# Adaptive-norm projection, pooling and SSD step with Strassen-style matrix products

A Trainium2 kernel in Tile, and a series of changes to it. Each change is traced through the code, then its result is given.

`first()` loads the rows of x, scales each by its reciprocal root mean square and turns them on the TensorEngine into the `tf` tiles. `c_turn` fills `scT` with the transposed Silu of `c9`; `ada_mm` and `ada_end` make the shifts and scales in `md`, and `h_make` splits the modulated rows into high and low parts `hh_` and `hl_`. Most input projections run as pairs of column blocks through a Strassen scheme, with weights split the same way, and pooling and convolution units follow from the list handed to `run_units`. Intermediates such as `gate_d` and `dts_d` go through DRAM tiles, while SBUF and PSUM tiles share slots by tag. The framework derives the semaphore waits from overlapping accesses, and `in_line` also chains the instructions of `first()` on each engine in traced order.

## The inputs

The reference program's inputs, by name, type and shape:

~~~text
x_prompt: float32 [1, 1024, 1024]
x_sample: float32 [8, 8, 1024]
state_pool: float32 [1, 8, 15, 512]
state_conv: float32 [1, 8, 3, 3072]
state_ssm: float32 [1, 8, 32, 64, 128]
c_prompt: float32 [1, 1024]
c_sample: float32 [8, 1024]
w_ada: float32 [1, 1024, 3072]
b_ada: float32 [1, 3072]
norm_g: float32 [1, 1024]
w_in: float32 [1, 1024, 8224]
conv_w: float32 [1, 4, 3072]
conv_b: float32 [1, 3072]
dt_bias: float32 [1, 32]
a_log: float32 [1, 32]
d_skip: float32 [1, 32]
ssm_norm_g: float32 [1, 2048]
pool_w: float32 [1, 4, 128, 128]
pool_scale: float32 [1, 512]
w_pool_out: float32 [1, 512, 1024]
w_ssm_out: float32 [1, 2048, 1024]
w_o: float32 [1, 1024, 1024]
final_g: float32 [1024]
~~~

## The kernel

This version passes the check below. Parts that the changes do not touch are left out, as marked.

~~~python
from contextlib import ExitStack
import concourse.bass as bass
import concourse.tile as tile
from concourse import mybir
from concourse.masks import make_identity
from concourse._compat import with_exitstack
F32 = mybir.dt.float32
F32R = mybir.dt.float32r
AF = mybir.ActivationFunctionType
ALU = mybir.AluOpType
PSUM = bass.MemoryType.PSUM
DRAM = bass.MemoryType.DRAM
PRI = 0
PRIO = 2000
PW = (1,)
RAW = 3
TCKW = dict(schedule_with_timeline_sim=True)
P = 128
D = 1024
KT = D // P
SEQ = 1024
NB = 8
NS = 64
T = SEQ + NS
DI = 2048
NH = 32
NG = 4
DP = 512
DX = 3072
CH = 128
NC = SEQ // CH
EPS = 1e-6
C_UP, C_ZP, C_Z, C_X, C_DT, C_G = 0, 512, 1024, 3072, 6144, 6176
XG = (2, 5, 9)
BLK = tuple((a * 128, min(b * 128, 1088) - a * 128) for a, b in zip((0,) + XG, XG))
GB = ((0, 384), (384, 352), (736, 352))
WINS = (2, 4, 8, 16)
HF, SB = T // 2, T // 4
FAR = 1e30
@with_exitstack
def tile_pool_ssd_step(
# ... lines 42 to 46 left out
):
    nc = tc.nc
    uid = [0]
    def nm(s):
        uid[0] += 1
        return f"{s}_{uid[0]}"
    cp = ctx.enter_context(tc.tile_pool(name="cp", bufs=1))
    wp = ctx.enter_context(tc.tile_pool(name="wp", bufs=3))
    sm = ctx.enter_context(tc.tile_pool(name="sm", bufs=2))
    dr = ctx.enter_context(tc.tile_pool(name="dr", bufs=1, space=DRAM))
    psA = ctx.enter_context(tc.tile_pool(name="psA", bufs=3, space=PSUM))
    psB = ctx.enter_context(tc.tile_pool(name="psB", bufs=5, space=PSUM))
    kept = []
    def open_(name, bufs, side="left"):
        cm = tc.tile_pool(name=name, bufs=bufs, side=side, reuse_waits="tile")
        kept.append(cm)
        return cm.__enter__()
    def close(n=1):
        for _ in range(n):
            kept.pop().__exit__(None, None, None)
# ... lines 67 to 69 left out
    right = tc.tile_pool(name="tf", bufs=1, side="right", reuse_waits="tile")
    tfp = right.__enter__()
    def G(shape=(P, T), dt=F32):
        return hp.tile(list(shape), dt, tag="G", name=nm("G"), bufs=8)
    def R(shape=(P, T), dt=F32):
        return hs.tile(list(shape), dt, tag="R", name=nm("R"), bufs=3)
    def Y4(pool, dt=F32R):
        return pool.tile([P, 4, T], dt, tag="Y", name=nm("Y"), bufs=2)
    def PB():
        return psB.tile([P, 512], F32, tag="ps", name=nm("ps"))
    def PA():
        return psA.tile([P, 512], F32, tag="mm", name=nm("mm"))
    def const(shape, name, dt=F32):
        return cp.tile(shape, dt, tag=name, name=name)
    load = nc.sync.dma_start
    store_ = nc.scalar.dma_start
    mm = nc.tensor.matmul
    act = nc.scalar.activation
    V = nc.vector
    ident = const([P, P], "ident")
    make_identity(nc, ident)
    blk = const([NS, NB], "blk")
    nc.gpsimd.memset(blk, 1.0)
    nc.gpsimd.affine_select(blk, blk, [[-8, NB]], ALU.is_ge, 0.0, base=0, channel_multiplier=1)
    nc.gpsimd.affine_select(blk, blk, [[8, NB]], ALU.is_ge, 0.0, base=7, channel_multiplier=-1)
    ones = const([P, P], "ones")
    nc.gpsimd.memset(ones, 1.0)
    eps = const([P, 1], "eps")
    nc.gpsimd.memset(eps, EPS)
    rc = const([P, 15], "rc")
    for t in range(15):
        nc.gpsimd.memset(rc[:, t:t + 1], 1.0 / (t + 1))
    c9 = R([NB + 1, D])
    store_(c9[0:1, :], c_prompt)
    store_(c9[1:NB + 1, :], c_sample)
    act(rc[:, 0:1], eps, AF.Silu)
    nc.gpsimd.memset(rc[:, 0:1], 1.0)
    vb = sm.tile([44, P], F32, tag="stc", name="vb", bufs=4)
    store_(vb[0:16, :], b_ada[0, 0:2048].rearrange("(m p) -> m p", p=P))
    store_(vb[16:24, :], norm_g[0].rearrange("(m p) -> m p", p=P))
    store_(vb[24:40, :], ssm_norm_g[0].rearrange("(m p) -> m p", p=P))
    store_(vb[40:44, :], pool_scale[0].rearrange("(m p) -> m p", p=P))
    scT = const([P, KT, 32], "scT")
    nc.gpsimd.memset(scT, 0.0)
    vT = const([P, 44], "vT")
    pscl = vT[:, 40:44]
    def c_turn():
        act(c9, c9, AF.Silu)
        ps = PB()
        for k in range(KT):
            nc.tensor.transpose(ps[:, k * 9:k * 9 + 9], c9[:, k * P:(k + 1) * P], ident[:9, :9])
        V.tensor_copy(scT[:, :, 0:9], ps[:, :72].rearrange("p (k b) -> p k b", b=9))
    def v_turn():
        ps = PB()
        nc.tensor.transpose(ps[:, :44], vb, ident[:44, :44])
        V.tensor_copy(vT, ps[:, :44])
        V.tensor_scalar(vT[:, 8:16], vT[:, 8:16], 1.0, None, ALU.add)
    def split(raw, kept=None, ncols=P, eng=None):
        hi = wp.tile([P, 4, P], F32R, tag="whi", name=nm("whi"), bufs=4)
        lo = wp.tile([P, 4, P], F32R, tag="wlo", name=nm("wlo"), bufs=4)
        ins = act(hi[:, :, :ncols], raw[:, :, :ncols], AF.Copy)
        if kept is not None:
            kept.append(ins.ins)
        (eng or nc.gpsimd).tensor_tensor(lo[:, :, :ncols], raw[:, :, :ncols], hi[:, :, :ncols].bitcast(F32), ALU.subtract)
        return hi, lo
    def raw_(shape=(P, 4, P)):
        return pa.tile(list(shape), F32, tag="raw", name=nm("raw"), bufs=RAW)
# ... lines 137 to 144 left out
    def wcols(c0):
        return lambda: prep(w_in[0, :, c0:c0 + P], KT)
    xr = []
    xbig = [Y4(hs, F32), Y4(hs, F32)]
    ss = const([P, 9], "ss")
    rs = const([P, 9], "rs")
    hh_ = [None] * KT
    hl_ = [None] * KT
    def x_load(i):
        n = P if i < 8 else NS
        xt = R([P, D]) if i == 8 else xbig[i // 4][:, i % 4, :D]
        load(xt[:n], x_prompt[0, i * P:(i + 1) * P, :] if i < 8 else x_sample.rearrange("b t d -> (b t) d"))
        xr.append((xt, n))
    def x_square(i, eng):
        xt, n = xr[i]
        sqj = pa.tile([P, D], F32, tag="rawA", name=nm("sqj"), bufs=3)
        if eng is V:
            V.scalar_tensor_tensor(sqj[:n], xt[:n], 1.0, xt[:n], ALU.mult, ALU.mult, accum_out=ss[:n, i:i + 1])
        else:
            act(sqj[:n], xt[:n], AF.Square, accum_out=ss[:n, i:i + 1])
    def x_root(a, b):
        n = xr[a][1]
        act(rs[:n, a:b], ss[:n, a:b], AF.Sqrt, bias=eps[:n], scale=1.0 / D)
    def x_unit(a, b):
        n = xr[a][1]
        V.reciprocal(rs[:n, a:b], rs[:n, a:b])
        for i in range(a, b):
            (nc.gpsimd if i in (5, 6) else V).tensor_scalar(xr[i][0][:n], xr[i][0][:n], rs[:n, i:i + 1], None, ALU.mult)
    tf = [None] * KT
    def x_turn(g3, k, eng=None):
        if g3 == 0:
            tf[k] = tfp.tile([P, T], F32, tag="tf", name=nm("tf"), bufs=8)
        px = PB()
        c = 0
        for i in range((0, *XG)[g3], XG[g3]):
            xt, n = xr[i]
            nc.tensor.transpose(px[:, c:c + n], xt[:n, k * P:(k + 1) * P], ident[:n, :n])
            c += n
        o = BLK[g3][0]
        if eng is not V and k % 2:
            act(tf[k][:, o:o + c], px[:, :c], AF.Copy)
        else:
            V.tensor_copy(tf[k][:, o:o + c], px[:, :c])
    pm, wraw = [None] * 2, {}
    wbig = [Y4(hp, F32), Y4(hp, F32)]
    md = const([P, 16, 9], "md")
    def ada_load(part, k):
        w = wbig[k // 4][:, k % 4, :D] if part == 0 else G((P, D))
        wraw[part, k] = w.rearrange("p (s c) -> p s c", s=2)
        load(wraw[part, k], w_ada[0, k * P:(k + 1) * P, 0:2 * D].rearrange("p (s h c) -> p s h c", s=2, h=2)[:, :, part])
    def ada_mm(part, k):
        if k == 0:
            pm[part] = PB()
        for j in range(4):
            mm(pm[part][32 * j:32 * j + 32, :256], scT[:, k, :], wraw[part, k][:, j // 2, j % 2 * 256:j % 2 * 256 + 256],
               start=(k == 0), stop=(k == KT - 1))
    def ada_end(part):
        mr = pa.tile([P, 256], F32, tag="rawA", name=nm("mr"), bufs=3)
        act(mr, pm[part][:, :256], AF.Copy)
        ps = PB()
        for i in range(2):
            nc.tensor.transpose(ps[:, i * P:(i + 1) * P], mr[:, i * P:(i + 1) * P], ident)
        pv = ps[:, :256].rearrange("p (i j b) -> p j i b", i=2, j=4)
        for s in (1, 0):
            m4 = slice(8 * s + 4 * part, 8 * s + 4 * part + 4)
            V.tensor_tensor(md[:, m4].rearrange("p (j i) b -> p j i b", i=2), pv[:, 2 * s:2 * s + 2, :, 0:9],
                            vT[:, m4].rearrange("p (j i) -> p j i", i=2).unsqueeze(3).to_broadcast([P, 2, 2, 9]), ALU.add)
            if s:
                V.tensor_tensor(md[:, m4], md[:, m4],
                                vT[:, 16 + 4 * part:20 + 4 * part].unsqueeze(2).to_broadcast([P, 4, 9]), ALU.mult)
# ... lines 215 to 219 left out
    def h_make(g3, ks):
        o, w = BLK[g3]
        e = min(o + w, SEQ) - o
        def low(k):
            V.tensor_tensor(hl_[k][:, o:o + w], tf[k][:, o:o + w], hh_[k][:, o:o + w].bitcast(F32), ALU.subtract)
        for k in ks:
            if hh_[k] is None:
                hh_[k], hl_[k] = h_tile(k, 0), h_tile(k, 1)
            t = tf[k][:, o:o + w]
            hi = hh_[k][:, o:o + w]
            sc, sh = md[:, 8 + k], md[:, k]
            if e == w:
                act(hi, t, AF.Identity, scale=sc[:, 0:1], bias=sh[:, 0:1])
            if k % 2:
                act(t[:, :e], t[:, :e], AF.Identity, scale=sc[:, 0:1], bias=sh[:, 0:1])
            else:
                V.tensor_scalar(t[:, :e], t[:, :e], sc[:, 0:1], sh[:, 0:1], ALU.mult, ALU.add)
            if e < w:
                ts_ = t[:, e:w].rearrange("p (b i) -> p b i", i=8)
                V.tensor_tensor(ts_, ts_, sc[:, 1:9].unsqueeze(2).to_broadcast([P, NB, 8]), ALU.mult)
                V.tensor_tensor(ts_, ts_, sh[:, 1:9].unsqueeze(2).to_broadcast([P, NB, 8]), ALU.add)
                act(hi, t, AF.Copy)
            if k > ks[0]:
                low(k - 1)
        low(ks[-1])
    line = [0, {}]
    def in_line(engines, begin=False):
        traced = nc.cur_bb.bb.instructions
        for i in traced[len(traced) if begin else line[0]:]:
            if i.engine in engines:
                if i.engine in line[1]:
                    tc.add_manual_dep(i, line[1][i.engine], mybir.DependencyInfo(
                        mybir.DependencyClass.NoSync, mybir.DependencyReason.DATA), reason="in_line")
                line[1][i.engine] = i.name
        line[0] = len(traced)
    def gemm(w, rh, rl, nk, done, blocks=GB):
        for _ in gemm_(w, rh, rl, nk, done, blocks):
            pass
    def gemm_(w, rh, rl, nk, done, blocks=GB):
        for o, n in blocks:
            ps = PA()
# ... lines 261 to 271 left out
    cvT = pa.tile([P, 120], F32, tag="cvT", name="cvT")
    def late_loads():
        va = sm.tile([120, P], F32, tag="stc", name="va", bufs=4)
# ... lines 275 to 278 left out
        dk = sm.tile([16, 2], F32, tag="rsm", name="dk")
        load(dk, d_skip[0].rearrange("(m h) -> m h", h=2))
        yield
        dx = sm.tile([16, 2, 64], F32, tag="stc", name="dx", bufs=4)
# ... lines 283 to 288 left out
    def dram(name, shape, dt=F32):
        return dr.tile(list(shape), dt, tag=name, name=name)
# ... lines 291 to 300 left out
    def behind(engine, n=0):
        of = (i for i in reversed(nc.cur_bb.bb.instructions) if i.engine == engine)
        for _ in range(n):
            next(of)
        return tc.issue_after(next(of))
    def splits():
        jobs = [(w_pool_out[0, :, m * P:(m + 1) * P], None, wp_d[m]) for m in range(8)]
        jobs += [(w_ssm_out[0, g * 512:(g + 1) * 512, m * P:(m + 1) * P], 24 + 4 * g, ws_d[g][m])
                 for g in range(NG) for m in range(8)]
        raws, made = {}, [0]
        def paced():
            return highs[min(made[0] + 3, len(highs) - 1)]
        def begin(n):
            raws[n] = gas[0].tile([P, 4, P], F32, tag="pw", name=nm("pw"), bufs=2)
            with tc.issue_after(paced()):
                store_(raws[n], jobs[n][0].rearrange("(k p) c -> p k c", p=P))
        def halve(n):
            raw, gain = raws[n], jobs[n][1]
            hi = gas[0].tile([P, 4, P], F32R, tag="ph", name=nm("ph"), bufs=1)
            with tc.issue_after(paced()):
                if gain is not None:
                    for k in range(4):
                        act(raw[:, k], raw[:, k], AF.Copy, scale=vT[:, gain + k:gain + k + 1])
                act(hi, raw, AF.Copy)
                store_(jobs[n][2][:, 0], hi.bitcast(F32))
            nc.gpsimd.tensor_tensor(raw.bitcast(F32R), raw, hi.bitcast(F32), ALU.subtract)
        def end(n):
            with behind(mybir.EngineType.SP):
                load(jobs[n][2][:, 1], raws.pop(n))
        at = {}
        for n in range(len(jobs)):
            for f, step in ((end, 5), (begin, 0), (halve, 3)):
                at.setdefault(n * 17 // 5 + step, []).append((f, n))
        for t in range(max(at) + 1):
            made[0] += 1
            for f, n in sorted(at.get(t, ()), key=lambda x: x[1]):
                f(n)
            yield
    def wtiles():
        return [wp.tile([P, 4, P], F32R, tag=t, name=nm(t), bufs=4) for t in ("whi", "wlo")]
    def ready(d):
        def ws():
            with tc.high_priority(PRI):
                hi, lo = wtiles()
                load(hi.bitcast(F32), d[:, 0])
                load(lo.bitcast(F32), d[:, 1])
            return [(hi, lo)]
        return ws
    S2, S1, S3 = [None] * 4, [None] * 4, [None] * 4
    def a_part(i, j):
        sl = lambda s: slice(HF * i + SB * s, HF * i + SB * s + SB)
        return lambda k, s: (hh_[4 * j + k][:, sl(s)], hl_[4 * j + k][:, sl(s)])
    def s_part(lst):
        return lambda k, s: (lst[k][:, 0, SB * s:SB * s + SB], lst[k][:, 1, SB * s:SB * s + SB])
    def s4_part(k, s):
        sl = slice(HF + SB * s, HF + SB * s + SB)
        return hh_[k][:, sl], hl_[k][:, sl]
    def combine():
        L_, R_ = slice(0, HF), slice(HF, T)
        big = []
        def parts(src, hi, lo):
            act(hi, src, AF.Copy)
            V.tensor_tensor(lo, src, hi.bitcast(F32), ALU.subtract)
        def room(lst, k):
            if lst is S1:
                lst[k] = (hs.tile([P, 2, HF], F32R, tag="sq", name="S1", bufs=1) if k == 3 else R((P, 2, HF), F32R))
            else:
                if k == 0:
                    big.append(Y4(hs).rearrange("p k (j n) -> p k j n", j=2))
                lst[k] = big[-1][:, k]
        def part(lst, k, src):
            room(lst, k)
            parts(src, lst[k][:, 0], lst[k][:, 1])
        def low(k):
            V.tensor_tensor(S2[k][:, 1], tf[k][:, L_], S2[k][:, 0].bitcast(F32), ALU.subtract)
        for k in range(4):
            a, b = tf[k], tf[k + 4]
            room(S2, k)
            V.tensor_tensor(b[:, R_], a[:, R_], b[:, R_], ALU.add)
            V.tensor_tensor(a[:, R_], a[:, L_], a[:, R_], ALU.subtract)
            V.tensor_tensor(a[:, L_], b[:, R_], a[:, L_], ALU.subtract)
            act(S2[k][:, 0], a[:, L_], AF.Copy)
            if k:
                low(k - 1)
            if k < 3:
                yield
        low(3)
        yield
        for k in range(4):
            part(S3, k, tf[k][:, R_])
        yield
        for k in range(4):
            a, b = tf[k], tf[k + 4]
            V.tensor_tensor(b[:, L_], b[:, L_], a[:, L_], ALU.subtract)
            part(S1, k, b[:, R_])
            if k % 2:
                yield
        for k in range(4):
            parts(tf[k + 4][:, L_], hh_[k][:, R_], hl_[k][:, R_])
            if k % 2:
                yield
    highs = []
    def pair_w(c0, c1, pri, early):
        def run():
            with tc.high_priority(pri):
                raws = []
                for j in range(2):
                    r = pa.tile([P, 4, 2, P], F32, tag="rawA", name=nm("rawA"), bufs=3)
                    rows_ = w_in[0, j * 512:(j + 1) * 512]
                    if c1 == c0 + P:
                        load(r, rows_[:, c0:c0 + 2 * P].rearrange("(k p) (t c) -> p k t c", p=P, c=P))
                    else:
                        for t, c in enumerate((c0, c1)):
                            load(r[:, :, t], rows_[:, c:c + P].rearrange("(k p) c -> p k c", p=P))
                    raws.append(r)
            b11, b12, b21, b22 = raws[0][:, :, 0], raws[0][:, :, 1], raws[1][:, :, 0], raws[1][:, :, 1]
            w = []
            def add(x):
                with tc.high_priority(pri):
                    w.append(split(x, highs, eng=V if early else None))
            def diff(dst, x, y, op=ALU.subtract, eng=V):
                with tc.high_priority(pri):
                    eng.tensor_tensor(dst, x, y, op)
            def first_steps():
                t3, t2 = raw_(), raw_()
                diff(t3, b22, b12)
                diff(t2, t3, b11, ALU.add)
                yield
                add(b11)
                add(b21)
                diff(b21, t2, b21)
                yield
                add(b21)
                add(t2)
                yield
                add(t3)
                yield
                diff(b12, b12, b11)
                add(b12)
                yield
                add(b22)
                yield
            def steps():
                t3, t2 = raw_(), raw_()
                diff(t3, b22, b12)
                yield
                diff(t2, t3, b11, ALU.add)
                add(t2)
                add(t3)
                yield
                diff(b12, b12, b11)
                add(b12)
                add(b21)
                diff(t2, t2, b21, eng=nc.gpsimd)
                add(t2)
                add(b22)
                yield
            if early:
                return w, first_steps()
            add(b11)
            prep_q.append(steps())
            return w, prep_q[-1]
# ... lines 463 to 477 left out
    def strassen(w, d0, d1, early=False):
        def tmp(tag):
            return pa.tile([P, 2, SB], F32, tag=tag, name=nm(tag))
        def add(x, y):
            return lambda s, p: V.tensor_tensor(y[:, s], x[:, s], p, ALU.add)
        def out(d, o, x, buf, op=ALU.add):
            def use(s, p):
                def put(dst, a=0, b=SB, v=lambda t: t):
                    V.tensor_tensor(dst, v(x[:, s, a:b]), v(p[:, a:b]), op)
                d(o + SB * s, SB, put, buf)
            return use
        def fourth(s, p):
            out(d1, HF, u3, c2)(s, p)
            add(u2, u2)(s, p)
# ... lines 492 to 524 left out
    def pair(c0, c1, f0, f1, pri=PRI, early=False):
        def opening(w, hook):
# ... lines 527 to 531 left out
            later.extend(its)
        def run(w):
            w, prep = w
            prep_q.remove(prep)
            for _ in prep:
                pass
            its = [f0, f1]
            for n, _ in enumerate(strassen(w, *[next(it) for it in its])):
                between(n)
                yield
            between(6)
            yield
            for it in its:
                next(it, None)
            later.extend(its)
        get_w = pair_w(c0, c1, pri, early)
        def ws():
            w = get_w()
            for it in (f0, f1):
                next(it)
            return w
# ... lines 553 to 567 left out
    def to_dram(func, dst):
        yield
        def done(o, n, comb, buf):
            s = (o % HF) // SB
            comb(buf[:, s])
            act(buf[:, s], buf[:, s], func)
            if s:
                store_(dst[:, o + n - HF:o + n], buf.rearrange("p s n -> p (s n)"))
        yield done
    def dt_w():
        raw = tfp.tile([P, KT, NH], F32, tag="dtw", name="dtw", bufs=1)
        load(raw, w_in[0, :, C_DT:C_DT + NH].rearrange("(k p) c -> p k c", p=P))
        return raw
    def dt_block(w, i):
        o, n = BLK[i]
        ps = PA()
        for kk in range(2):
            for part in (hh_, hl_):
                for r in range(4):
                    k = 4 * kk + r
                    mm(ps[32 * r:32 * r + 32, :n], w[:, k, :], part[k][:, o:o + n].bitcast(F32),
                       start=(kk == 0 and part is hh_), stop=(kk == 1 and part is hl_))
        s = pa.tile([P, HF], F32, tag=("s1", "u2", "u3")[i], name=nm("dts"))
        act(s[:, :n], ps[:, :n], AF.Identity, bias=dtb[:, 0:1])
        store_(dts_d[:, o:o + n], s[:, :n])
    gas = []
    CW_ = SEQ + 3 + 11 * NB
    def GA(shape):
        return gas[0].tile(list(shape), F32, tag="GA", name=nm("GA"), bufs=7)
    def small(shape, tag, bufs):
        return gas[0].tile(list(shape), F32, tag=tag, name=nm(tag), bufs=bufs)
    yp_ = [None] * 4
    def u_unit(gi):
        L = gi + 1
        stp = sm.tile([120, P], F32, tag="stc", name=nm("stp"), bufs=4)
        load(stp, state_pool[0, :, :, gi * P:(gi + 1) * P].rearrange("b t c -> (b t) c"))
        pwt = sm.tile([P, P], F32, tag="stc", name=nm("pwt"), bufs=4)
# ... lines 605 to 607 left out
        us = small([P, NB, 23], "us", 1)
        def done(o, n, comb, buf):
            e = min(o + n, SEQ) - o
            comb(up[:, 15 + o:15 + o + e], 0, e)
            if e < n:
                comb(us[:, :, 15:23], e, n, lambda t: t.rearrange("p (b t) -> p b t", t=8))
# ... lines 614 to 618 left out
        u64 = sm.tile([P, NB, 8], F32, tag="rsm", name=nm("u64"))
        act(u64, us[:, :, 15:23], AF.Copy)
        u15 = sm.tile([P, 27], F32, tag="t27", name=nm("u15"))
# ... lines 622 to 638 left out
        e = sm.tile([P, 15], F32, tag="edge", name=nm("edge"), bufs=1)
# ... lines 640 to 646 left out
        nc.tensor.transpose(ps[:15, :P], u15[:, 0:15], ident)
        nc.tensor.transpose(ps[:NS, P:2 * P], u64.rearrange("p b t -> p (b t)"), ident)
        o15, o64 = [sm.tile([n, P], F32, tag="o27", name=nm("o15")) for n in (15, NS)]
        act(o15, ps[:15, :P], AF.Copy)
        act(o64, ps[:NS, P:2 * P], AF.Copy)
        store_(new_pool_p[0, 0, :, gi * P:(gi + 1) * P], o15)
        store_(new_pool_s[0, :, 7:15, gi * P:(gi + 1) * P], o64)
        y = up[:, :T]
        for o, n in BLK:
            ps = PB()
            mm(ps[:, :n], pwt, d[:, o:o + n], start=True, stop=True)
            act(y[:, o:o + n], ps[:, :n], AF.Copy, scale=pscl[:, gi:gi + 1])
        yp_[gi] = y
        yield 1
    def zp_unit(gi):
        yield
        sz = GA([P, T])
        def done(o, n, comb, buf):
            comb(sz[:, o:o + n])
            act(sz[:, o:o + n], sz[:, o:o + n], AF.Silu)
        yield done
        yield
        V.tensor_tensor(sz, yp_[gi], sz, ALU.mult)
        store_(yp_d[:, gi], sz)
        yield 1
    gate_d = dram("gate_d", [NB + 1, D])
    gw, gp2 = {}, []
    def gate_load(k):
        gw[k] = hs.tile([P, D], F32, tag="sq", name=nm("gk"), bufs=1) if k % 4 == 3 else R((P, D))
        load(gw[k], w_ada[0, k * P:(k + 1) * P, 2 * D:])
    def gate_mm(k):
        if k == 0:
            gp2.append(PB())
        for j in range(4):
            mm(gp2[0][32 * j:32 * j + 32, :256], scT[:, k, :], gw[k][:, 256 * j:256 * j + 256], start=(k == 0), stop=(k == KT - 1))
    def gate_bias():
        bg = tfp.tile([P, 256], F32, tag="bg", name="bg", bufs=1)
        nc.gpsimd.memset(bg, 0.0)
        for j in range(4):
            load(bg[32 * j:32 * j + NB + 1], b_ada[0, 2 * D + 256 * j:2 * D + 256 * j + 256].partition_broadcast(NB + 1))
        return bg
    def gate_end(bg):
        V.tensor_tensor(bg, gp2[0][:, :256], bg, ALU.add)
        for j in range(4):
            load(gate_d[:, 256 * j:256 * j + 256], bg[32 * j:32 * j + NB + 1])
    def first():
        ET = mybir.EngineType
        every = (ET.PE, ET.Activation, ET.DVE, ET.Pool, ET.SP)
        in_line(every, True)
        raws = {}
        def w_load(t, j):
# ... lines 698 to 701 left out
        def w_split(t, j, eng=None):
            w[t, j] = split(raws[t, j], eng=eng)
        banks = {}
        def products(bi, ks):
            o, n = BLK[bi]
            for t in range(2):
                if (bi, t) not in banks:
                    banks[bi, t] = (PB if (bi, t) in ((1, 1), (2, 0), (2, 1)) else PA)()[:, :n]
            for k in ks:
                for t in range(2):
                    ps = banks[bi, t]
                    hi, lo = w[t, k // 4]
                    a, b = hi[:, k % 4, :], lo[:, k % 4, :]
                    rh, rl = hh_[k][:, o:o + n], hl_[k][:, o:o + n]
                    mm(ps, a, rh, start=(k == 0), stop=False)
                    mm(ps, b, rh, start=False, stop=False)
                    mm(ps, a, rl, start=False, stop=(k == KT - 1))
        tags = iter(("s1", "u2", "u3", "c2", "s1", "u2"))
        def done(bi, t):
            o, n = BLK[bi]
            buf = pa.tile([P, HF], F32, tag=next(tags), name=nm("g0"))
            act(buf[:, :n], banks[bi, t], AF.Sigmoid)
            store_(gs_d[t][:, o:o + n], buf[:, :n])
        for i in range(9):
            x_load(i)
        for k in range(KT):
            if k == KT - 2:
                w_load(0, 0)
                w_load(1, 0)
            ada_load(0, k)
        for k in range(KT):
            if k == 2:
                w_load(0, 1)
                w_load(1, 1)
            ada_load(1, k)
        late = late_loads()
        next(late)
        x_square(0, V)
        x_square(1, V)
        c_turn()
        x_root(0, 2)
        x_unit(0, 2)
        x_square(2, None)
        x_square(3, None)
        x_root(2, 4)
        for k in range(4):
            x_turn(0, k, V)
        x_unit(2, 4)
        x_square(4, None)
        x_root(4, 5)
        for k in range(4, 8):
            x_turn(0, k)
        x_unit(4, 5)
        x_square(5, None)
        x_square(6, None)
        for k in range(4):
            x_turn(1, k)
        x_square(7, V)
        x_root(5, 8)
        x_unit(5, 8)
        x_square(8, None)
        x_root(8, 9)
        for k in range(4, 8):
            x_turn(1, k)
        x_unit(8, 9)
        v_turn()
        ada_mm(0, 0)
        for k in range(4):
            x_turn(2, k)
            if k % 2:
                ada_mm(0, 1 + k // 2)
        w_split(0, 0)
        w_split(1, 0)
        ada_mm(0, 3)
        x_turn(2, 4)
        ada_mm(0, 4)
        x_turn(2, 5)
        ada_mm(0, 5)
        ada_mm(0, 6)
        ada_mm(0, 7)
        x_turn(2, 6)
        ada_end(0)
        h_make(0, range(4))
        x_turn(2, 7)
        products(0, range(4))
        h_make(1, range(4))
        ada_mm(1, 0)
        ada_mm(1, 1)
        w_split(0, 1, V)
        w_split(1, 1, V)
        products(1, range(4))
        h_make(2, range(4))
        for k in range(2, 8):
            ada_mm(1, k)
        products(2, range(2))
        dtw = dt_w()
        run, (wz, wst) = light[0][1], light[0][0]()
        bg = gate_bias()
        for k in range(4):
            gate_load(k)
        next(wst)
        ada_end(1)
        products(2, range(2, 4))
        for bi in range(3):
            h_make(bi, range(4, 8))
        for bi in range(3):
            products(bi, range(4, 8))
            for k in range(2 * bi, min(2 * bi + 2, 4)):
                gate_mm(k)
                gate_load(k + 4)
        next(wst)
        for bi in range(3):
            for t in range(2):
                done(bi, t)
        sums = combine()
        for i in range(3):
            dt_block(dtw, i)
            next(sums)
        for k in range(4, 8):
            gate_mm(k)
        next(late, None)
        next(sums)
        gate_end(bg)
        next(wst)
        def hook(n):
            if 0 < n < 4:
                next(wst)
            if n < 5:
                next(sums)
        run(wz, hook)
        in_line(every)
    def conv_unit(mc, dst):
        stc = sm.tile([24, P], F32, tag="stc", name=nm("stc"), bufs=4)
        load(stc, state_conv[0, :, :, mc * P:(mc + 1) * P].rearrange("b t c -> (b t) c"))
        yield
        rp = GA([P, CW_])
        seg = rp[:, SEQ + 3:CW_].rearrange("p (b t) -> p b t", t=11)
        V.memset(rp[:, 0:3], 0.0)
        ps = PB()
        nc.tensor.transpose(ps[:, :24], stc, ident[:24, :24])
        act(seg[:, :, 0:3], ps[:, :24].rearrange("p (b t) -> p b t", t=3), AF.Copy)
        def done(o, n, comb, buf):
            e = min(o + n, SEQ) - o
            comb(rp[:, 3 + o:3 + o + e], 0, e)
            if e < n:
                comb(seg[:, :, 3:11], e, n, lambda t: t.rearrange("p (b t) -> p b t", t=8))
        yield done
        t27 = sm.tile([P, 27], F32, tag="t27", name=nm("t27"))
        act(t27[:, 0:24].rearrange("p (s t) -> p s t", t=3),
            rp[:, SEQ:SEQ + 88].rearrange("p (s t) -> p s t", t=11)[:, :, 0:3], AF.Copy)
        act(t27[:, 24:27], rp[:, SEQ + 88:SEQ + 91], AF.Copy)
        n = CW_ - 3
        d = GA([P, CW_])
        act(d[:, :n], rp[:, 0:n], AF.Identity, scale=cvT[:, mc:mc + 1], bias=cvT[:, 96 + mc:97 + mc])
        yield
# ... lines 857 to 861 left out
        s64 = sm.tile([P, NB, 8], F32, tag="rsm", name=nm("s64"))
        act(d[:, :SEQ], d[:, :SEQ], AF.Silu)
        act(s64, d[:, SEQ + 3:CW_].rearrange("p (b t) -> p b t", t=11)[:, :, 0:8], AF.Silu)
        store_(dst[:, :SEQ], d[:, :SEQ])
        store_(dst[:, SEQ:], s64.rearrange("p b t -> p (b t)"))
        ps = PB()
        nc.tensor.transpose(ps[:27, :P], t27, ident)
        o27 = sm.tile([27, P], F32, tag="o27", name=nm("o27"))
        act(o27, ps[:27, :P], AF.Copy)
        store_(new_conv_p[0, 0, :, mc * P:(mc + 1) * P], o27[0:3])
        store_(new_conv_s[0, :, :, mc * P:(mc + 1) * P], o27[3:27])
        yield 1
    H0B = 4
    def dt_end():
        nc.gpsimd.memset(mask, 1.0)
        nc.gpsimd.affine_select(mask, mask, [[1, P]], ALU.is_ge, 0.0, base=0, channel_multiplier=-1)
        nc.gpsimd.memset(maskS, 1.0)
        nc.gpsimd.affine_select(maskS, maskS, [[8, NB], [1, 8]], ALU.is_ge, 0.0, base=0, channel_multiplier=-1)
        nc.gpsimd.affine_select(maskS, maskS, [[-8, NB], [0, 8]], ALU.is_ge, 0.0, base=0, channel_multiplier=1)
        nc.gpsimd.tensor_copy(blkS.rearrange("p (b i) -> p b i", i=8), blk.unsqueeze(2).to_broadcast([NS, NB, 8]))
        for rr in range(3):
            nc.gpsimd.tensor_copy(blk3[32 * rr:32 * rr + 32], blk[:32, 0:4])
        F = 9 * NH
        s0 = sp.tile([P, 8 * P], F32, tag="dec", name="s0", bufs=2)
        s1 = sp.tile([P, NS], F32, tag="bt", name="s1", bufs=2)
        load(s0, dts_d[:, :SEQ])
        load(s1, dts_d[:, SEQ:])
        A = sp.tile([P, NH], F32, tag="A", name="A", bufs=1)
        load(A, a_log[0].partition_broadcast(P))
        def tmp(tag, bufs):
            return sp.tile([P, 512], F32, tag=tag, name=nm(tag), bufs=bufs)[:, :F]
# ... lines 893 to 947 left out
        sel3 = sp.tile([NS, 2, 3, 32], F32, tag="hst", name="sel3", bufs=2)
# ... lines 949 to 958 left out
        for c0 in range(0, 9, 4):
# ... lines 960 to 965 left out
            at = sp.tile([P, 512], F32, tag="xd", name=nm("at"), bufs=2)[:NH]
# ... lines 967 to 969 left out
            else:
                store_(acs_d[NC, :, :NS], at[:, :NS])
                E = sp.tile([P, 512], F32, tag="h0", name=nm("E"), bufs=H0B)[:NH]
                act(E[:, :NS], at[:, :NS], AF.Exp, scale=-1.0)
                store_(E_d, E[:, :NS])
    SSTEPS = 18
    def decays(dec, g, c):
        S = P if c < NC else NS
        load(dec, acs_d[c, 8 * g:8 * g + 8, :S].partition_broadcast(S))
# ... lines 979 to 985 left out
    def exps(dec, g, c):
        S = P if c < NC else NS
# ... lines 988 to 1003 left out
    def spt(shape, tag, bufs, dt=F32):
        return sp.tile(list(shape), dt, tag=tag, name=nm(tag), bufs=bufs)
    def ssd_samples(g):
        S = NS
# ... lines 1008 to 1111 left out
    def cc(m):
        return C_X + m * P
# ... lines 1114 to 1116 left out
    def bcpair(g):
        return pair(cc(16 + g), cc(20 + g), conv_unit(16 + g, xbc_d[g][:, 4]), conv_unit(20 + g, xbc_d[g][:, 5]))
    def upair(gi):
        return pair(C_UP + gi * P, C_ZP + gi * P, u_unit(gi), zp_unit(gi))
    def gpair(c0, func, d):
        return pair(c0, c0 + P, to_dram(func, d[0]), to_dram(func, d[1]), PRI, c0 == C_Z)
# ... lines 1123 to 1131 left out
    LAST = 10
    hst = [None] * NG
    CKL = ("sz", "xD", "v")
    def ckt(shape, tag, bufs=2):
        return (cl if tag in CKL else ca if tag in ("dec", "xb", "cE") else ck).tile(list(shape), F32, tag=tag, name=nm(tag), bufs=bufs)
# ... lines 1137 to 1232 left out
    p_in = p_split()
    def run_units(units, ahead=1, beside=None):
        pend = {}
        widx = [i for i, u in enumerate(units) if u[0] is not None]
# ... lines 1237 to 1250 left out
        while later:
            step()
    def plain(f):
        return (None, lambda w: f())
    def weave(main, side):
        out, j = [], 0
        for i, u in enumerate(main):
            out.append(u)
            e = (i + 1) * len(side) // len(main)
            out += side[j:e]
            j = e
        return out
    def to_conv():
        nonlocal right
        right.__exit__(None, None, None)
        right = tc.tile_pool(name="ga", bufs=1, side="right", reuse_waits="tile")
        gas.append(right.__enter__())
    def to_ssd():
        nonlocal right, sd, sp, mask, maskS, blkS, dtT, acT, wdT, wd3, blk3, Elb
        right.__exit__(None, None, None)
        sd_cm = tc.tile_pool(name="sd", bufs=1, side="right", reuse_waits="tile")
        sd = sd_cm.__enter__()
        right_all.append(sd_cm)
        def one(shape, name):
            return sd.tile(shape, F32, tag=name, name=name, bufs=1)
        mask, maskS, blkS = one([P, P], "mask"), one([NS, NB, 8], "maskS"), one([NS, NS], "blkS")
        dtT, acT, wdT = one([P, 9, NH], "dtT"), one([P, 9, NH], "acT"), one([P, 9, NH], "wdT")
        wd3, blk3, Elb = one([96, 2, NH], "wd3"), one([96, 4], "blk3"), one([P, NC, NH], "Elb")
        right = tc.tile_pool(name="sp", bufs=2, side="right", reuse_waits="tile")
        sp = right.__enter__()
        dt_steps.append(dt_end())
        next(dt_steps[0])
    dt_steps = []
    right_all = []
    sd = sp = mask = maskS = blkS = dtT = acT = wdT = wd3 = blk3 = Elb = None
    def pool_rows():
        with behind(mybir.EngineType.SP):
            load(new_pool_s[0, :, 0:7, :], state_pool[0, :, 8:15, :])
    first()
    units = [plain(to_conv), light[1], plain(pool_rows)]
    units += weave(heavy, light[2:-LAST])
    pre = splits()
    units.append(plain(lambda: [None for _ in pre]))
    units.append(plain(to_ssd))
    acc = [None] * 8
    yh, yl = [None] * NG, [None] * NG
    run_units(units, 1, lambda: next(pre, None))
    side = iter([it for g in range(NG) for it in [ssd_samples(g)] * SSTEPS])
    due, made_ = [0.0], [0]
    FIRST = 14
    def samples_beside():
        due[0] += 1
        if due[0] == 7 * LAST - 4:
            with behind(mybir.EngineType.SP):
                next(p_in)
        if due[0] == 7 * LAST - 3:
            with behind(mybir.EngineType.SP):
                first_g.append(R())
                load(first_g[0], gp_d[0])
                first_ws[0] = ready(wp_d[0])()
        if due[0] == 7 * LAST - 2:
            next(p_in)
            with behind(mybir.EngineType.SP):
# ... lines 1314 to 1331 left out
    SPARE = 7
    def to_chunks():
        nonlocal right, ca
        right.__exit__(None, None, None)
        right = tc.tile_pool(name="ca", bufs=3, side="right", reuse_waits="tile")
# ... lines 1337 to 1352 left out
    right = tc.tile_pool(name="ck", bufs=2, side="right", reuse_waits="tile")
    ck = right.__enter__()
    sq_acc = hs.tile([P, T], F32, tag="sq", name="sq_acc", bufs=1)
    def P_unit(m):
        def run(w):
            if m == 0:
                sg = first_g[0]
            else:
                sg = R()
                with behind(mybir.EngineType.SP):
                    load(sg, gp_d[m])
            def done(o, n, ps):
                V.tensor_tensor(sg[:, o:o + n], ps[:, :n], sg[:, o:o + n], ALU.mult)
            yield from gemm_(w, ph_, pl_, 4, done)
            store_(m1_d[m], sg)
        return (ready(wp_d[m]), run)
    def S_unit(g, m, done):
        def run(w):
            rh = [yh[g][:, q] for q in range(4)]
            rl = [yl[g][:, q] for q in range(4)]
            yield from gemm_(w, rh, rl, 4, done(m))
        return (ready(ws_d[g][m]), run)
    def s_done(m):
        if acc[m] is None:
            acc[m] = G()
            def done(o, n, ps, a=acc[m]):
                act(a[:, o:o + n], ps[:, :n], AF.Copy)
        else:
            def done(o, n, ps, a=acc[m]):
                V.tensor_tensor(a[:, o:o + n], ps[:, :n], a[:, o:o + n], ALU.add)
        return done
# ... lines 1384 to 1400 left out
    def wo_splits():
        raws = {}
        for n in range(18):
            if n < 16:
                raws[n] = ck.tile([P, 512], F32, tag="pw", name=nm("pw"), bufs=2)
# ... lines 1406 to 1409 left out
            if n < 16:
                hi = ck.tile([P, 512], F32R, tag="ph", name=nm("ph"), bufs=1)
# ... lines 1412 to 1416 left out
    RATE = 2.56
    FRONT = 4
    def products(t):
        nonlocal made
        while made < RATE * t:
            next(pc_, None)
            made += 1
# ... lines 1424 to 1455 left out
    mp = ctx.enter_context(tc.tile_pool(name="mp", bufs=8, side="right", reuse_waits="tile"))
    mq = open_("mq", 5)
    def M(shape=(P, T), dt=F32):
        return mq.tile(list(shape), dt, tag="m", name=nm("m"))
    def M8(shape, dt=F32R):
        return mp.tile(list(shape), dt, tag="m8", name=nm("m8"))
# ... lines 1462 to 1470 left out
    for c in range(9):
        n = min(P, T - c * P)
        dg = sm.tile([P, P], F32, tag="stc", name=nm("dg"), bufs=4)[:n, :n]
# ... lines 1474 to 1487 left out
    def m_split(k, mem):
        sh = sm.tile([P, P], F32R, tag="stc", name=nm("sh"), bufs=4)
# ... lines 1490 to 1502 left out
    def m_done(m):
# ... lines 1504 to 1510 left out
        a = acc[m]
        def done(o, n, ps):
            s = slice(o, o + n)
            V.tensor_tensor(a[:, s], ps[:, :n], a[:, s], ALU.add)
            if m < 7:
                s = slice(0, T)
                if o + n < T:
                    return
            V.tensor_tensor(a[:, s], a[:, s], r[:, s], ALU.mult)
            (nc.gpsimd if m < 7 else V).tensor_tensor(a[:, s], a[:, s], mt[:, s], ALU.add)
        return done
    def tail_unit(m):
        pf, run_ = S_unit(3, m, m_done)
        def run(w):
            for _ in run_(w):
                pass
            if m < 5:
                wo_prep(m, M)
            if m < 7:
                m_split(m, M8 if m < 4 else G)
            if m < 5:
                with tc.high_priority(PRIO):
                    samples[m]()
# ... lines 1534 to 1536 left out
    slots = [y[:, q] for y in y4 for q in range(4)]
    def late(shape, dt=F32R):
        return slots.pop(0)[:, :shape[1]]
    for k in (5, 6):
# ... lines 1541 to 1545 left out
    def w2k(tag):
        return wp.tile([P, 512], F32, tag=tag, name=nm("half"), bufs=4)
# ... lines 1548 to 1586 left out
    for i in range(8):
# ... lines 1588 to 1594 left out
        if last_:
            q, s3 = hs.tile([P, T], F32, tag="sq", name="q", bufs=1)[:, :D], const([P, 4], "s3")
# ... lines 1597 to 1629 left out
_INS = ['x_prompt', 'x_sample', 'state_pool', 'state_conv', 'state_ssm', 'c_prompt', 'c_sample', 'w_ada', 'b_ada',
        'norm_g', 'w_in', 'conv_w', 'conv_b', 'dt_bias', 'a_log', 'd_skip', 'ssm_norm_g', 'pool_w', 'pool_scale',
        'w_pool_out', 'w_ssm_out', 'w_o', 'final_g']
_OUTS = [((1, 1024, 1024), 'float32'), ((8, 8, 1024), 'float32'), ((1, 1, 15, 512), 'float32'),
         ((1, 1, 3, 3072), 'float32'), ((1, 1, 32, 64, 128), 'float32'), ((1, 8, 15, 512), 'float32'),
         ((1, 8, 3, 3072), 'float32'), ((1, 8, 32, 64, 128), 'float32')]
def kernel(**inputs):
# ... lines 1637 to 1641 left out
    for name in _INS:
        a = _np.ascontiguousarray(inputs[name])
        arrays[f"in_{name}"] = a
        args.append(nc.dram_tensor(f"in_{name}", a.shape, mybir.dt.from_np(a.dtype), kind="ExternalInput").ap())
    for i, (shape, dtype) in enumerate(_OUTS):
        dt = mybir.dt.from_np(_np.dtype(dtype))
        args.append(nc.dram_tensor(f"out_{i}", shape, dt, kind="ExternalOutput").ap())
    with tile.TileContext(nc, **TCKW) as tc:
        tile_pool_ssd_step(tc, *args)
# ... lines 1651 to 1653 left out
~~~

## The check

Each version is built for the chip and then run in the instruction-level simulator with its race detector on. The run must end, and the outputs must be finite and agree with the reference within bounds. A version can fail by a data race (a PSUM bank conflict among them), a semaphore race, a deadlock, NaN or inf, wrong values, a read of memory that it has not written, or a refusal by the build. The simulator fills memory that was never written with NaN and refuses most reads of bytes that still belong to an earlier tile. Tile gives a tile its slot at its first write; tiles of one tag take their slots in the order in which the code first writes them, while other ready work may be reordered; a deadlock over slots is found when the kernel is built.

## Change 1, to the kernel above

~~~diff
--- before.py
+++ after.py
@@ -102,8 +102,6 @@
     c9 = R([NB + 1, D])
     store_(c9[0:1, :], c_prompt)
     store_(c9[1:NB + 1, :], c_sample)
-    act(rc[:, 0:1], eps, AF.Silu)
-    nc.gpsimd.memset(rc[:, 0:1], 1.0)
     vb = sm.tile([44, P], F32, tag="stc", name="vb", bufs=4)
     store_(vb[0:16, :], b_ada[0, 0:2048].rearrange("(m p) -> m p", p=P))
     store_(vb[16:24, :], norm_g[0].rearrange("(m p) -> m p", p=P))
~~~

The change deletes the early Silu activation that writes rc[:, 0:1] from eps, together with the memset that sets this column back to 1.0. Two things are to be checked: whether rc[:, 0:1] holds 1.0 wherever rc is read later, and whether the Silu in c_turn reads c9 only after both store_ transfers into it have landed.

`for t in range(15):` runs `nc.gpsimd.memset(rc[:, t:t + 1], 1.0 / (t + 1))`, and trip t = 0 writes 1.0 into `rc[:, 0:1]` on all 128 partitions. The deleted lines stood after that loop: the activation replaced the column by the Silu of 1e-6, and the memset put 1.0 back. With both gone, the loop's 1.0 stays, and a later read of the column is ordered behind that memset. `eps` was only read by the deleted activation, and its own memset remains for `x_root`.

`c9` has nine rows: one `store_` fills row 0 and the other rows 1 to 8. `c_turn` begins with `act(c9, c9, AF.Silu)`, which overlaps both writes, so the framework holds it until both transfers have completed; the transposes read its result. The deleted activation produced no operand of `c_turn`. The Trainium skill, "ScalarE: Activation LUTs", states that a table load is placed before every activation that needs one, so this Silu has its table.

Verdict: it passes the check.

Result: the version passed the check.

## Change 2, on top of change 1

~~~diff
--- before.py
+++ after.py
@@ -107,6 +107,8 @@
     store_(vb[16:24, :], norm_g[0].rearrange("(m p) -> m p", p=P))
     store_(vb[24:40, :], ssm_norm_g[0].rearrange("(m p) -> m p", p=P))
     store_(vb[40:44, :], pool_scale[0].rearrange("(m p) -> m p", p=P))
+    act(rc[:, 0:1], eps, AF.Sqrt)
+    nc.gpsimd.memset(rc[:, 0:1], 1.0)
     scT = const([P, KT, 32], "scT")
     nc.gpsimd.memset(scT, 0.0)
     vT = const([P, 44], "vT")
@@ -167,7 +169,7 @@
         n = xr[a][1]
         V.reciprocal(rs[:n, a:b], rs[:n, a:b])
         for i in range(a, b):
-            (nc.gpsimd if i in (5, 6) else V).tensor_scalar(xr[i][0][:n], xr[i][0][:n], rs[:n, i:i + 1], None, ALU.mult)
+            V.tensor_scalar(xr[i][0][:n], xr[i][0][:n], rs[:n, i:i + 1], None, ALU.mult)
     tf = [None] * KT
     def x_turn(g3, k, eng=None):
         if g3 == 0:
@@ -421,11 +423,10 @@
                     eng.tensor_tensor(dst, x, y, op)
             def first_steps():
                 t3, t2 = raw_(), raw_()
+                add(b11)
+                add(b21)
                 diff(t3, b22, b12)
                 diff(t2, t3, b11, ALU.add)
-                yield
-                add(b11)
-                add(b21)
                 diff(b21, t2, b21)
                 yield
                 add(b21)
@@ -573,7 +574,7 @@
                 store_(dst[:, o + n - HF:o + n], buf.rearrange("p s n -> p (s n)"))
         yield done
     def dt_w():
-        raw = tfp.tile([P, KT, NH], F32, tag="dtw", name="dtw", bufs=1)
+        raw = pa.tile([P, KT, NH], F32, tag="rawA", name="dtw", bufs=3)
         load(raw, w_in[0, :, C_DT:C_DT + NH].rearrange("(k p) c -> p k c", p=P))
         return raw
     def dt_block(w, i):
@@ -736,7 +737,6 @@
         next(late)
         x_square(0, V)
         x_square(1, V)
-        c_turn()
         x_root(0, 2)
         x_unit(0, 2)
         x_square(2, None)
@@ -751,11 +751,11 @@
             x_turn(0, k)
         x_unit(4, 5)
         x_square(5, None)
+        x_square(7, V)
         x_square(6, None)
+        x_root(5, 8)
         for k in range(4):
             x_turn(1, k)
-        x_square(7, V)
-        x_root(5, 8)
         x_unit(5, 8)
         x_square(8, None)
         x_root(8, 9)
@@ -763,24 +763,22 @@
             x_turn(1, k)
         x_unit(8, 9)
         v_turn()
-        ada_mm(0, 0)
+        for k in range(2):
+            x_turn(2, k)
+        c_turn()
+        for k in range(2, 4):
+            x_turn(2, k)
         for k in range(4):
-            x_turn(2, k)
-            if k % 2:
-                ada_mm(0, 1 + k // 2)
+            ada_mm(0, k)
         w_split(0, 0)
         w_split(1, 0)
-        ada_mm(0, 3)
+        for k in range(4, 8):
+            ada_mm(0, k)
         x_turn(2, 4)
-        ada_mm(0, 4)
-        x_turn(2, 5)
-        ada_mm(0, 5)
-        ada_mm(0, 6)
-        ada_mm(0, 7)
-        x_turn(2, 6)
         ada_end(0)
         h_make(0, range(4))
-        x_turn(2, 7)
+        for k in range(5, 8):
+            x_turn(2, k)
         products(0, range(4))
         h_make(1, range(4))
         ada_mm(1, 0)
@@ -792,34 +790,26 @@
         for k in range(2, 8):
             ada_mm(1, k)
         products(2, range(2))
+        ada_end(1)
         dtw = dt_w()
-        run, (wz, wst) = light[0][1], light[0][0]()
-        bg = gate_bias()
-        for k in range(4):
-            gate_load(k)
-        next(wst)
-        ada_end(1)
         products(2, range(2, 4))
         for bi in range(3):
             h_make(bi, range(4, 8))
         for bi in range(3):
             products(bi, range(4, 8))
-            for k in range(2 * bi, min(2 * bi + 2, 4)):
-                gate_mm(k)
-                gate_load(k + 4)
+        run, (wz, wst) = light[0][1], light[0][0]()
         next(wst)
-        for bi in range(3):
+        for bi in range(2):
             for t in range(2):
                 done(bi, t)
         sums = combine()
+        next(sums)
+        for t in range(2):
+            done(2, t)
+        next(late, None)
         for i in range(3):
             dt_block(dtw, i)
             next(sums)
-        for k in range(4, 8):
-            gate_mm(k)
-        next(late, None)
-        next(sums)
-        gate_end(bg)
         next(wst)
         def hook(n):
             if 0 < n < 4:
@@ -869,6 +859,36 @@
         store_(new_conv_p[0, 0, :, mc * P:(mc + 1) * P], o27[0:3])
         store_(new_conv_s[0, :, :, mc * P:(mc + 1) * P], o27[3:27])
         yield 1
+    gate_d = dram("gate_d", [NB + 1, D])
+    sel9 = const([P, NB + 1], "sel9")
+    nc.gpsimd.tensor_tensor(sel9, ident[:, 0:9], ident[:, 32:41], ALU.add)
+    nc.gpsimd.tensor_tensor(sel9, sel9, ident[:, 64:73], ALU.add)
+    nc.gpsimd.tensor_tensor(sel9, sel9, ident[:, 96:105], ALU.add)
+    def gate_unit(half):
+        c = slice(2 * D + half * 512, 2 * D + half * 512 + 512)
+        def ws():
+            out = []
+            for j in range(4):
+                w = GA([P, 2, 512])
+                load(w, w_ada[0, 2 * j * P:(2 * j + 2) * P, c].rearrange("(k p) c -> p k c", p=P))
+                out.append(w)
+            return out
+        def run(w):
+            bg = GA([P, 512])[:NB + 1]
+            load(bg, b_ada[0, c].partition_broadcast(NB + 1))
+            pg = PB()
+            for kk in range(2):
+                for r in range(4):
+                    k = 4 * kk + r
+                    mm(pg[32 * r:32 * r + 32, :], scT[:, k, :], w[k // 2][:, k % 2], start=(kk == 0), stop=(kk == 1))
+            gs = pa.tile([P, 512], F32, tag="c2", name=nm("gs"))
+            act(gs, pg, AF.Copy)
+            yield
+            ps = PB()
+            mm(ps[:NB + 1, :], sel9, gs, start=True, stop=True)
+            V.tensor_tensor(bg, ps[:NB + 1, :], bg, ALU.add)
+            store_(gate_d[:, half * 512:half * 512 + 512], bg)
+        return (ws, run)
     H0B = 4
     def dt_end():
         nc.gpsimd.memset(mask, 1.0)
@@ -1285,8 +1305,8 @@
         with behind(mybir.EngineType.SP):
             load(new_pool_s[0, :, 0:7, :], state_pool[0, :, 8:15, :])
     first()
-    units = [plain(to_conv), light[1], plain(pool_rows)]
-    units += weave(heavy, light[2:-LAST])
+    units = [plain(to_conv), light[1], gate_unit(0), light[2], gate_unit(1), plain(pool_rows)]
+    units += weave(heavy, light[3:-LAST])
     pre = splits()
     units.append(plain(lambda: [None for _ in pre]))
     units.append(plain(to_ssd))
~~~

The change reorders first() and first_steps, adds a Sqrt activation on rc, moves dtw to rawA, and computes the gate in two gate_unit units after first() instead of inside it. Two things are to be checked: whether mr, dtw and the two pair_w tiles can each obtain a rawA slot in code order, and whether gate_unit writes all of gate_d with complete sums over k.

Tag "rawA" has three slots. `first()` now traces `ada_end(1)`, then `dtw = dt_w()`, then `light[0][0]()` with its two `r` tiles. The readers of `mr` are the two transposes in `ada_end(1)`, and `mr` is filled from `pm[1]`, so its slot returns without help from the other three tiles. `dtw` and the two `r` tiles then fill the three slots. `dt_block` needs `hh_[4]` to `hh_[7]`, which come from the `md` that `ada_end(1)` has already written, so no request waits on a later one.

In `gate_unit`, `k = 4 * kk + r`, so partitions 32r to 32r+31 of `pg` sum k = r and k = 4 + r. The Trainium skill, "PSUM — Partial Sum Buffer", says that groups in different quadrants of a bank are independent. Column b of `sel9` is 1 at rows b, 32+b, 64+b and 96+b, so the second `mm` adds all eight k. `c_turn()` precedes `ada_mm(0, 0)`, so `scT` is filled. The two halves store columns 0:512 and 512:1024 of all nine rows.

Verdict: it passes the check.

Result: the version passed the check.

## Change 3, to the kernel above

~~~diff
--- before.py
+++ after.py
@@ -575,7 +575,7 @@
                 store_(dst[:, o + n - HF:o + n], buf.rearrange("p s n -> p (s n)"))
         yield done
     def dt_w():
-        raw = tfp.tile([P, KT, NH], F32, tag="dtw", name="dtw", bufs=1)
+        raw = pa.tile([P, KT, NH], F32, tag="rawA", name="dtw", bufs=3)
         load(raw, w_in[0, :, C_DT:C_DT + NH].rearrange("(k p) c -> p k c", p=P))
         return raw
     def dt_block(w, i):
~~~

The change allocates the dtw tile in dt_w from pool pa under tag rawA with three buffers, instead of from tfp under its own tag. Two things are to be checked: whether every rawA tile first written between dt_w and the last dt_block, mr in ada_end(1) included, can obtain a slot, and whether dtw keeps its contents until dt_block has read them.

Tag "rawA" has three slots. `first()` traces `dtw` in `dt_w()`, then the two `r` tiles of `pair_w` through `light[0][0]()`, then `mr` in `ada_end(1)`. The first three take all the slots, so `act(mr, pm[part][:, :256], AF.Copy)` waits for one of them to be released.

`dtw` is released after `dt_block(dtw, 2)`. `dt_block` reads `hh_[4]` to `hh_[7]`, which `h_make(bi, range(4, 8))` makes from the `md` columns that `ada_end(1)` derives from `mr`. The `r` tiles are released after the splits in `first_steps`. The one `next(wst)` before `ada_end(1)` issues only two `diff` calls; every split's `act` is traced later, and `in_line(every)` chains Activation instructions in traced order, behind the copy into `mr`.

So `mr` needs a slot of `dtw` or `r`, and each of these needs `mr` first. `gate_load(4)` stalls too: `gw[0]` to `gw[2]` hold the three "R" slots, and `gate_mm(0)` follows `products(0, range(4, 8))` on the PE chain. `dtw` keeps its contents, but the build cannot finish the schedule.

Verdict: it deadlocks.

Result: the version deadlocked.

~~~text
DeadlockException: Deadlock detected!
Tile R_101_773 (needed by I-774, InstDMACopy from kernel.py::676) is waiting for a slot of tag 'R' of pool 'hs' (bufs=3); all of that tag's slots are held by R_84_660, R_85_662, R_86_664.
Tile mr_90_672 (needed by I-673, InstActivation from kernel.py::203) is waiting for a slot of tag 'rawA' of pool 'pa' (bufs=3); all of that tag's slots are held by dtw_648, rawA_82_650, rawA_83_652.
If the tiles on a line above must be live at the same time, raise bufs= for their tag or give some of them another tag.
  line 1649, in kernel: with tile.TileContext(nc, **TCKW) as tc:
~~~

## Change 4, to the kernel above

~~~diff
--- before.py
+++ after.py
@@ -738,7 +738,6 @@
         next(late)
         x_square(0, V)
         x_square(1, V)
-        c_turn()
         x_root(0, 2)
         x_unit(0, 2)
         x_square(2, None)
@@ -753,11 +752,11 @@
             x_turn(0, k)
         x_unit(4, 5)
         x_square(5, None)
+        x_square(7, V)
         x_square(6, None)
+        x_root(5, 8)
         for k in range(4):
             x_turn(1, k)
-        x_square(7, V)
-        x_root(5, 8)
         x_unit(5, 8)
         x_square(8, None)
         x_root(8, 9)
~~~

The change takes the c_turn() call out from after x_square(1, V) and moves x_square(7, V) and x_root(5, 8) ahead of the x_turn(1, k) calls for k below 4. Two things are to be checked: whether columns 5 to 7 of ss are written before x_root(5, 8) reads them, and whether scT holds the transposed Silu of c9 when ada_mm reads it.

`x_square(5, None)`, `x_square(7, V)` and `x_square(6, None)` each write one column of `ss` through `accum_out=ss[:n, i:i + 1]`, and all three now stand before `x_root(5, 8)`. Its Sqrt reads `ss[:n, 5:8]` and is ordered behind both engines' writes. `x_turn(1, k)` reads the row tiles `xr[2]` to `xr[4]`, and `x_unit(5, 8)` still follows the root. This place holds.

`scT` is set to 0.0 by `nc.gpsimd.memset(scT, 0.0)`, and the copy that puts data in it is `V.tensor_copy(scT[:, :, 0:9], ...)` inside `c_turn`. The diff removes the call and puts none back: the sequence reaches `ada_mm(0, 0)` with `v_turn()` alone done. Each `mm` there takes `scT[:, k, :]` as its stationary operand, so eight products of zero leave `pm` at zero.

`ada_end` then adds only `vT`. The shift becomes the bias and the scale (1 + bias) times `norm_g`, alike for all nine conditioning rows. `gate_mm` sums zeros as well. The zeros are finite, so nothing turns to NaN, but `h_make` loses the conditioning and the outputs are wrong.

Verdict: it gives wrong values.

Result: the version gave wrong values.

~~~text
output 0 (1, 1024, 1024): relative error 9.034e-01 (under 2e-2 is asked for); farthest at (0, 290, 893): -2.2506260871887207 for 8.772378921508789
output 1 (8, 8, 1024): relative error 8.871e-01 (under 2e-2 is asked for); farthest at (1, 3, 533): 1.567979335784912 for -6.059954643249512
output 2 (1, 1, 15, 512): relative error 4.057e-01 (under 2e-2 is asked for); farthest at (0, 0, 6, 440): 1.4360096454620361 for -0.3271966278553009
output 3 (1, 1, 3, 3072): relative error 4.100e-01 (under 2e-2 is asked for); farthest at (0, 0, 1, 2910): 0.0009639561176300049 for -1.8538384437561035
output 4 (1, 1, 32, 64, 128): relative error 6.198e-01 (under 2e-2 is asked for); farthest at (0, 0, 9, 6, 17): 0.1665794402360916 for 3.5736141204833984
[cut]
~~~

## Change 5, to the kernel above

~~~diff
--- before.py
+++ after.py
@@ -871,6 +871,36 @@
         store_(new_conv_p[0, 0, :, mc * P:(mc + 1) * P], o27[0:3])
         store_(new_conv_s[0, :, :, mc * P:(mc + 1) * P], o27[3:27])
         yield 1
+    gate_d = dram("gate_d", [NB + 1, D])
+    sel9 = const([P, NB + 1], "sel9")
+    nc.gpsimd.tensor_tensor(sel9, ident[:, 0:9], ident[:, 32:41], ALU.add)
+    nc.gpsimd.tensor_tensor(sel9, sel9, ident[:, 64:73], ALU.add)
+    nc.gpsimd.tensor_tensor(sel9, sel9, ident[:, 96:105], ALU.add)
+    def gate_unit(half):
+        c = slice(2 * D + half * 512, 2 * D + half * 512 + 512)
+        def ws():
+            out = []
+            for j in range(4):
+                w = GA([P, 2, 512])
+                load(w, w_ada[0, 2 * j * P:(2 * j + 2) * P, c].rearrange("(k p) c -> p k c", p=P))
+                out.append(w)
+            return out
+        def run(w):
+            bg = GA([P, 512])[:NB + 1]
+            load(bg, b_ada[0, c].partition_broadcast(NB + 1))
+            pg = PB()
+            for kk in range(2):
+                for r in range(4):
+                    k = 4 * kk + r
+                    mm(pg[32 * r:32 * r + 32, :], scT[:, k, :], w[k // 2][:, k % 2], start=(kk == 0), stop=(kk == 1))
+            gs = pa.tile([P, 512], F32, tag="c2", name=nm("gs"))
+            act(gs, pg, AF.Copy)
+            yield
+            ps = PB()
+            mm(ps[:NB + 1, :], sel9, gs, start=True, stop=True)
+            V.tensor_tensor(bg, ps[:NB + 1, :], bg, ALU.add)
+            store_(gate_d[:, half * 512:half * 512 + 512], bg)
+        return (ws, run)
     H0B = 4
     def dt_end():
         nc.gpsimd.memset(mask, 1.0)
@@ -1287,8 +1317,8 @@
         with behind(mybir.EngineType.SP):
             load(new_pool_s[0, :, 0:7, :], state_pool[0, :, 8:15, :])
     first()
-    units = [plain(to_conv), light[1], plain(pool_rows)]
-    units += weave(heavy, light[2:-LAST])
+    units = [plain(to_conv), light[1], gate_unit(0), light[2], gate_unit(1), plain(pool_rows)]
+    units += weave(heavy, light[3:-LAST])
     pre = splits()
     units.append(plain(lambda: [None for _ in pre]))
     units.append(plain(to_ssd))
~~~

The change adds a second gate_d, sel9 and gate_unit, schedules gate_unit(0) and gate_unit(1) around light[2], and keeps the gate computation in first(). Two things are to be checked: whether gate_d as later read is one buffer holding the complete gate after both writers, and whether gate_unit's GA and c2 tiles can obtain slots beside those of the neighbouring units.

`gate_d` is one name of the enclosing function, and `gate_end` and `gate_unit` look it up when they run. `first()` is called after the second `gate_d = dram("gate_d", [NB + 1, D])`, so `gate_end` writes the second tile; the first tile is never written through that name and takes no slot. `gate_end` fills 4 × 256 columns. `gate_unit(0)` and `gate_unit(1)` then store 2 × 512 over the same nine rows, ordered behind it as write after write. Quadrant r of `pg` sums k = r and k = 4 + r, and `sel9` adds the four quadrants, so what stays is complete over all eight k.

Tag "GA" has seven slots, and a `gate_unit` writes five: four `w` and `bg`. The `w` tiles are read by eight `mm` calls that need only `scT`, ready since `c_turn()`, and a bank. `gs`, 512 wide in a "c2" tag that also serves 544, is read by one `mm` with `sel9`. None of these readers consumes a neighbour's tile, so the slots return on the unit's own work and no circle forms.

Verdict: it passes the check.

Result: the version passed the check.

## Change 6, on top of change 2

~~~diff
--- before.py
+++ after.py
@@ -668,26 +668,6 @@
         V.tensor_tensor(sz, yp_[gi], sz, ALU.mult)
         store_(yp_d[:, gi], sz)
         yield 1
-    gate_d = dram("gate_d", [NB + 1, D])
-    gw, gp2 = {}, []
-    def gate_load(k):
-        gw[k] = hs.tile([P, D], F32, tag="sq", name=nm("gk"), bufs=1) if k % 4 == 3 else R((P, D))
-        load(gw[k], w_ada[0, k * P:(k + 1) * P, 2 * D:])
-    def gate_mm(k):
-        if k == 0:
-            gp2.append(PB())
-        for j in range(4):
-            mm(gp2[0][32 * j:32 * j + 32, :256], scT[:, k, :], gw[k][:, 256 * j:256 * j + 256], start=(k == 0), stop=(k == KT - 1))
-    def gate_bias():
-        bg = tfp.tile([P, 256], F32, tag="bg", name="bg", bufs=1)
-        nc.gpsimd.memset(bg, 0.0)
-        for j in range(4):
-            load(bg[32 * j:32 * j + NB + 1], b_ada[0, 2 * D + 256 * j:2 * D + 256 * j + 256].partition_broadcast(NB + 1))
-        return bg
-    def gate_end(bg):
-        V.tensor_tensor(bg, gp2[0][:, :256], bg, ALU.add)
-        for j in range(4):
-            load(gate_d[:, 256 * j:256 * j + 256], bg[32 * j:32 * j + NB + 1])
     def first():
         ET = mybir.EngineType
         every = (ET.PE, ET.Activation, ET.DVE, ET.Pool, ET.SP)
@@ -737,6 +717,7 @@
         next(late)
         x_square(0, V)
         x_square(1, V)
+        c_turn()
         x_root(0, 2)
         x_unit(0, 2)
         x_square(2, None)
@@ -751,11 +732,11 @@
             x_turn(0, k)
         x_unit(4, 5)
         x_square(5, None)
-        x_square(7, V)
         x_square(6, None)
-        x_root(5, 8)
         for k in range(4):
             x_turn(1, k)
+        x_square(7, V)
+        x_root(5, 8)
         x_unit(5, 8)
         x_square(8, None)
         x_root(8, 9)
~~~

The change deletes the first gate_d and its gate functions, adds a c_turn() call after x_square(1, V), and moves x_square(7, V) and x_root(5, 8) after x_turn(1, k) for k below 4. Two things are to be checked: whether scT holds the transposed Silu of the loaded c9 when ada_mm reads it, and whether x_root(5, 8) precedes x_unit(5, 8) with ss complete.

`c_turn` begins with `act(c9, c9, AF.Silu)`, which overwrites its own input, and then transposes `c9` into `scT[:, :, 0:9]`. The version it starts from already calls `c_turn()` between the first two loops of `x_turn(2, k)`. The diff adds another call after `x_square(1, V)` and leaves that one standing, and no transfer reloads `c9` between the two.

The first call turns c into Silu(c), and the second, ordered behind it on the same tile, turns that into Silu(Silu(c)). An element of 1 becomes 0.731 and then 0.493. The second copy replaces all 72 filled columns of `scT` before `ada_mm(0, 0)`, so each `ada_mm`, and later both `gate_unit` runs, multiply by the doubly activated values. `md` and the gate are finite but wrong.

For the other place, `x_square(5, None)`, `x_square(6, None)` and `x_square(7, V)` all precede `x_root(5, 8)`, and `x_unit(5, 8)` follows it, so `ss` is complete there. The wrong modulation reaches the outputs through `h_make`.

Verdict: it gives wrong values.

Result: the version gave wrong values.

~~~text
output 0 (1, 1024, 1024): relative error 2.134e-01 (under 2e-2 is asked for); farthest at (0, 868, 952): 3.0243427753448486 for 4.9983811378479
output 1 (8, 8, 1024): relative error 2.057e-01 (under 2e-2 is asked for); farthest at (1, 7, 244): -3.8077988624572754 for -5.577943801879883
output 2 (1, 1, 15, 512): relative error 1.031e-01 (under 2e-2 is asked for); farthest at (0, 0, 4, 440): -1.1558784246444702 for -1.624342441558838
output 3 (1, 1, 3, 3072): relative error 1.029e-01 (under 2e-2 is asked for); farthest at (0, 0, 1, 2910): -1.3051481246948242 for -1.8538384437561035
output 4 (1, 1, 32, 64, 128): relative error 1.902e-01 (under 2e-2 is asked for); farthest at (0, 0, 30, 28, 2): 3.951349973678589 for 5.035372257232666
[cut]
~~~
